# A change to a kernel

A Trainium2 kernel in Tile for eight cores. Each change is traced through the code before it is run; then its result is given, and at the end why.

## The inputs

From the reference program:

~~~python
D_MODEL = 2048
BATCH = 1
SEQ = 256
DEPTH = 1
MEM_LEN = 256
D_MIX = D_MODEL
POOL_WIDTH = D_MIX // 4
POOL_WINDOWS = (2, 4, 8, 16)
POOL_GROUPS = len(POOL_WINDOWS)
POOL_GROUP_DIM = POOL_WIDTH // POOL_GROUPS
MLA_V_DIM = 128
MLA_HEADS = (D_MIX // 2) // MLA_V_DIM
MLA_NOPE_DIM = 128
MLA_ROPE_DIM = 64
MLA_QK_DIM = MLA_NOPE_DIM + MLA_ROPE_DIM
Q_LORA_RANK = 512
KV_LORA_RANK = 256
X_HEADS = 4
X_WIDTH = D_MIX // 4
X_HEAD_DIM = X_WIDTH // X_HEADS
D_FF = 5632
CONV_WIDTH = 3
ROPE_THETA = 10000.0
NORM_EPS = 1e-6
Q_BLOCK = 128
IN_COLS = POOL_WIDTH + Q_LORA_RANK + KV_LORA_RANK + MLA_ROPE_DIM + X_WIDTH
IN_SPLITS = (
    POOL_WIDTH,
    POOL_WIDTH + Q_LORA_RANK,
    POOL_WIDTH + Q_LORA_RANK + KV_LORA_RANK,
    POOL_WIDTH + Q_LORA_RANK + KV_LORA_RANK + MLA_ROPE_DIM,
)
kernel_name = "hybrid_pool_mla_memxattn_convglu"
_drawn_inputs = setup_float32
def setup_float32(seed: int = 0) -> dict:
    key = jax.random.key(0)
    ks = jax.random.split(key, 24)
    f32 = jnp.float32
    L = DEPTH
    def nrm(k, shape, scale):
        return jax.random.normal(k, shape, f32) * scale
    def gain(k, n):
        return 1.0 + 0.02 * jax.random.normal(k, (L, n), f32)
    return {
        "x": nrm(ks[0], (BATCH, SEQ, D_MODEL), 1.0),
        "mem": nrm(ks[1], (BATCH, MEM_LEN, D_MODEL), 1.0),
        "g_mix": gain(ks[2], D_MODEL),
        "w_in": nrm(ks[3], (L, D_MODEL, IN_COLS), D_MODEL ** -0.5),
        "g_q_lat": gain(ks[4], Q_LORA_RANK),
        "w_q_up": nrm(ks[5], (L, Q_LORA_RANK, MLA_HEADS * MLA_QK_DIM), Q_LORA_RANK ** -0.5),
        "g_kv_lat": gain(ks[6], KV_LORA_RANK),
        "w_kv_up": nrm(ks[7], (L, KV_LORA_RANK, MLA_HEADS * (MLA_NOPE_DIM + MLA_V_DIM)), KV_LORA_RANK ** -0.5),
        "g_q_mla": gain(ks[8], MLA_QK_DIM),
        "g_k_mla": gain(ks[9], MLA_QK_DIM),
        "w_pool": nrm(ks[10], (L, POOL_GROUPS, POOL_GROUP_DIM, POOL_GROUP_DIM), POOL_GROUP_DIM ** -0.5),
        "pool_scale": 1.0 + 0.1 * jax.random.normal(ks[11], (L, POOL_WIDTH), f32),
        "g_mem": gain(ks[12], D_MODEL),
        "w_mem_kv": nrm(ks[13], (L, D_MODEL, 2 * X_WIDTH), D_MODEL ** -0.5),
        "g_q_x": gain(ks[14], X_HEAD_DIM),
        "g_k_x": gain(ks[15], X_HEAD_DIM),
        "w_o": nrm(ks[16], (L, D_MIX, D_MODEL), D_MIX ** -0.5),
        "g_ffn": gain(ks[17], D_MODEL),
        "w_gate": nrm(ks[18], (L, D_MODEL, D_FF), D_MODEL ** -0.5),
        "w_up": nrm(ks[19], (L, D_MODEL, D_FF), D_MODEL ** -0.5),
        "conv_w": nrm(ks[20], (L, CONV_WIDTH, D_FF), CONV_WIDTH ** -0.5),
        "conv_b": nrm(ks[21], (L, D_FF), 0.01),
        "w_down": nrm(ks[22], (L, D_FF, D_MODEL), D_FF ** -0.5),
    }
def setup_float32(seed=0):
    import zlib
    import numpy as np
    out = dict(_drawn_inputs(seed))
    spreads = {}
    factors = {'g_mix': 5.477,
     'g_q_lat': 8.0,
     'g_kv_lat': 8.0,
     'g_q_mla': 8.0,
     'g_k_mla': 8.0,
     'g_mem': 8.0,
     'g_q_x': 8.0,
     'g_k_x': 8.0,
     'g_ffn': 4.067,
     'conv_b': 26.708}
    for name, (base, spread) in spreads.items():
        noise = np.random.default_rng([zlib.crc32(name.encode()), seed]).standard_normal(out[name].shape)
        drawn = base * np.exp(spread * noise) if base else spread * noise
        out[name] = __import__('jax').numpy.asarray(drawn.astype(out[name].dtype))
    for name, factor in factors.items():
        out[name] = (out[name] * factor).astype(out[name].dtype)
    return out
def setup_inputs():
    return {k: jnp.asarray(v).astype(jnp.bfloat16) for k, v in setup_float32(0).items()}
~~~

## The kernel

This version passes the check below. Parts that the changes do not touch are left out, as marked.

~~~python
import contextlib
import math
import numpy as np
import ml_dtypes
import concourse.bass as bass
from concourse import mybir
ACT = mybir.ActivationFunctionType
ALU = mybir.AluOpType
AX = mybir.AxisListType
BF = mybir.dt.bfloat16
# ... lines 11 to 16 stand in the diff
    return {
        "w_in": (None, None, a),
        "w_q_up": (None, None, a),
        "w_kv_up": (None, None, a),
        "w_pool": (None, ("core_a", "core_b"), None, "hbm"),
        "pool_scale": (None, a),
        "w_mem_kv": (None, None, a),
        "w_o": (None, None, a),
        "g_ffn": (None, a),
        "w_gate": (None, None, a),
        "w_up": (None, None, a),
        "conv_w": (None, None, a),
        "conv_b": (None, a),
        "w_down": (None, None, a),
    }
def _constants():
    bf = ml_dtypes.bfloat16
    tok = np.arange(256)
    band = np.zeros((4, 256, 256), np.float64)
    for g, w in enumerate((2, 4, 8, 16)):
        for t in range(256):
            lo = max(0, t - w + 1)
            band[g, lo : t + 1, t] += 1.0 / min(t + 1, w)
            band[g, t, t] -= 1.0
# ... lines 41 to 48 left out
    ident = np.eye(128)
    q = np.arange(128)
    mask = np.where(q[None, :] <= q[:, None], 0.0, -1e30)
    cb = np.concatenate([ident, mask], 1)
    iskey = np.array([1.0, 1.0, 0.0, 0.0]).reshape(4, 1, 1) * np.ones((4, 128, 1))
    flag = np.concatenate([iskey, 1.0 - iskey], 2).astype(np.float32)
    band = band.reshape(4, 128, 512)
    return (
# ... lines 57 to 59 left out
        np.ascontiguousarray(cb).astype(bf),
        flag,
    )
def kernel(tc, ins, outs):
# ... lines 64 to 69 left out
    cb_d = nc.inline_tensor(cb_np, "cb_const")
    I = {k: (v[0] if k not in ("w_pool",) else v[0, 0]) for k, v in ins.items()}
    out = outs[0][0]
    with tc.sbuf_pool(name="w", bufs=1) as W, tc.psum_pool(name="ps", bufs=1) as PS:
        nsm = [0]
        early = contextlib.ExitStack()
        EP = early.enter_context(tc.sbuf_pool(name="early", bufs=1))
        def T(shape, dt, name):
            return W.tile(shape, dt, name=name)
        def col(name=None):
            nsm[0] += 1
            return W.tile([128, 1], F32, name=name or f"col{nsm[0]}")
        nc.scalar.preload_act_table_set("natural_log_exp_and_others")
        nhalf = W.tile([128, 4], F32, name="nhalf")
        nc.gpsimd.memset(nhalf[:], -0.5)
        consts = {}
        def const(v):
            if v not in consts:
                consts[v] = W.tile([128, 1], F32, name=f"const{len(consts)}")
                nc.gpsimd.memset(consts[v][:], v)
            return consts[v][:]
        def rsqrt(dst, src, scale, bias):
            nsm[0] += 1
            ln = W.tile([128, src.shape[-1]], F32, name=f"ln{nsm[0]}")
            nc.scalar.activation(
                ln[:], src, ACT.Ln, scale=scale, bias=const(bias) if isinstance(bias, float) else bias
            )
            nc.scalar.activation(dst, ln[:], ACT.Exp, scale=-0.5)
            return ln
        def pst(name, dt=F32):
            return PS.tile([128, 512 if dt == F32 else 1024], dt, tag="t", bufs=4, name=name)
        def psb(name):
            return PS.tile([128, 512], F32, tag="b", bufs=4, name=name)[:, 0:256]
        x_n = EP.tile([128, 2, 2048], BF, name="x_n")
        m_n = EP.tile([128, 2, 2048], BF, name="m_n")
        w_in = EP.tile([128, 16, 232], BF, name="w_in_s")
        cb = T([128, 256], BF, "cb")
        ident = cb[:, 0:128]
        maskb = cb[:, 128:256]
        idh = T([128, 128], F16, "idh")
        gm2 = T([128, 2, 16], BF, "gm2")
        z = T([128, 2, 8, 232], F16, "z")
        z_mine = T([128, 2, 232], F16, "z_mine")
        mkv = T([128, 8, 256], F16, "mkv")
        mkv_mine = T([128, 2, 128], F16, "mkv_mine")
        yA = T([128, 8, 256], BF, "yA")
        yA_mine = T([128, 256], BF, "yA_mine")
        yB = T([128, 8, 256], BF, "yB")
        yB_mine = T([128, 256], BF, "yB_mine")
        hT = [T([128, 8, 256], BF, f"hT{j}") for j in range(2)]
        h_mine = [T([128, 256], BF, f"h_mine{j}") for j in range(2)]
        st = T([128, 8, 2], F32, "st")
        st_mine = T([128, 2], F32, "st_mine")
        aT = [T([128, 8, 256], BF, f"aT{i}") for i in range(5)]
        a_mine = [T([128, 256], BF, f"a_mine{i}") for i in range(6)]
        aT5 = T([128, 4, 256], BF, "aT5")
        oT = hT
        o_mine = [T([128, 256], BF, f"o_mine{t}") for t in range(2)]
# ... lines 128 to 134 stand in the diff
                inc = cc.remote_dma_broadcast_einops(dst, src, remote_sem=s, repeat=repeat, sizes=sizes)
                cc.wait_inc(s, inc, acquire=[acquire])
            def gate(dma, after):
                tc.add_manual_dep(
                    dma.ins, after.ins.name,
                    mybir.DependencyInfo(mybir.DependencyClass.Sync, mybir.DependencyReason.DATA),
                    reason="keep the DMA queues free for the exchange",
                )
            ld = nc.sync.dma_start
# ... lines 144 to 151 stand in the diff
            ld(out=w_in[:, 8:16, :], in_=w_inv[:, 8:16, :])
            ld(out=gm2[:, 1, :], in_=I["g_mem"].rearrange("(p k) -> p k", k=16))
            w_mem = EP.tile([128, 16, 128], BF, name="w_mem")
            ld(out=w_mem[:], in_=I["w_mem_kv"].rearrange("(p k) c -> p k c", k=16))
            ld(out=m_n[:, 0, :], in_=I["mem"][0:128, :])
            gkl = T([128, 2], BF, "gkl")
            ld(out=gkl[:], in_=I["g_kv_lat"].rearrange("(p k) -> p k", k=2))
            wkv = T([128, 2, 256], BF, "wkv")
            ld(out=wkv[:], in_=I["w_kv_up"].rearrange("(p k) c -> p k c", k=2))
            ld(out=m_n[:, 1, :], in_=I["mem"][128:256, :])
            pid_sp = nc.sync.partition_id()
            h_sp = pid_sp // 2
            flag = T([128, 2], F32, "flag")
            ld(out=flag[:], in_=flag_d[bass.ds(h_sp, 1), :, :].rearrange("o p c -> (o p) c"))
            ld(out=stg[44:45, :], in_=ins["g_q_mla"][:, 0:128])
            ld(out=stg[45:46, :], in_=ins["g_k_mla"][:, 0:128])
            ld(out=stg[51:52, 0:64], in_=ins["g_q_mla"][:, 128:192])
            ld(out=stg[51:52, 64:96], in_=ins["g_q_mla"][:, 160:192])
            ld(out=stg[51:52, 96:128], in_=ins["g_q_mla"][:, 128:160])
            ld(out=stg[46:47, :], in_=ins["g_q_x"][:, :])
            ld(out=stg[47:48, :], in_=ins["g_k_x"][:, :])
            pid_pe = nc.tensor.partition_id()
            h_pe = pid_pe // 2
            v_pe = h_pe * 256 + 1024 + (pid_pe % 2) * 64
            onesb = T([128, 1], BF, "onesb")
            nc.gpsimd.memset(onesb[:], 1.0)
            onesf = T([128, 128], F32, "onesf")
            nc.gpsimd.memset(onesf[:], 1.0)
            warm = T([128, 128], BF, "warm")
            nc.vector.memset(warm[:], 0.0)
            pw = psb("pw")
            for n in range(24):
                nc.tensor.matmul(pw[:, 0:128], warm[:], warm[:], start=True, stop=True)
            def transposed(xn, t, nm, gain=None):
                xT = EP.tile([128, 16, 128], BF if gain is None else F16, tag="xT", bufs=2, name=f"{nm}T{t}")
                for half in range(2):
                    ps = pst(f"{nm}tp{t}{half}", BF)
                    for k in range(8):
                        nc.tensor.transpose(ps[:, k * 128 : k * 128 + 128], xn[:, t, half * 8 + k :: 16], ident)
                    hk = slice(half * 8, half * 8 + 8)
                    src = ps.rearrange("p (k t) -> p k t", k=8)
                    if gain is not None:
                        nc.vector.tensor_tensor(
                            xT[:, hk, :], src, gain[:, hk].unsqueeze(2).broadcast_to([128, 8, 128]), ALU.mult
                        )
                    elif half == 0:
                        nc.vector.tensor_copy(xT[:, hk, :], src)
# ... lines 199 to 204 stand in the diff
                ms = col()
                nc.scalar.activation(scr[:], x_n[:, t, :], ACT.Square, scale=16.0 / math.sqrt(2048.0), accum_out=ms[:])
                rs = col()
                rsqrt(rs[:], ms[:], 1.0, 256.0 * EPS)
                rss.append(rs)
# ... lines 210 to 223 stand in the diff
            ldz(wq[:], I["w_q_up"].rearrange("(p k) c -> p k c", k=4))
            gql = T([128, 4], BF, "gql")
            ldz(gql[:], I["g_q_lat"].rearrange("(p k) -> p k", k=4))
            nat = T([128, 2, 2, 64], F16, "nat")
            ldz(nat[:], nat_d[:, :, :, :])
            band = T([128, 512], F16, "band")
            ldz(band[:], band_d[bass.ds(h_sp, 1), :, :].rearrange("o p c -> (o p) c"))
            gkr = T([128, 64], BF, "gkr")
            ldz(gkr[:], ins["g_k_mla"][:, 128:192].broadcast_to([128, 64]))
            cst = T([128, 256], F16, "cst")
            ldz(cst[:], cst_d[:, :])
            ldz(stg[50:51, 0:64], ins["pool_scale"][:, :])
            wpool = T([128, 64], BF, "wpool")
            ldz(wpool[:], I["w_pool"])
            ldz(stg[48:50, :], I["g_ffn"].rearrange("(j p) -> j p", p=128))
            cw = I["conv_w"].rearrange("j c -> (j c)")
            ldz(stg[0:33, 0:64], cw.rearrange("(r c) -> r c", c=64))
            ldz(stg[0:32, 64:128], cw[64:2112].rearrange("(r c) -> r c", c=64))
            ldz(stg[33:44, 0:64], I["conv_b"].rearrange("(r c) -> r c", c=64))
# ... lines 243 to 285 stand in the diff
                for s, nm in ((0, "w_gate"), (1, "w_up")):
# ... lines 287 to 294 stand in the diff
            wqs = T([128, 4, 256], F16, "wqs")
            for k in range(4):
                nc.vector.tensor_scalar(wqs[:, k, 0:192], wq[:, k, :], gql[:, k : k + 1], None, ALU.mult)
            nc.gpsimd.tensor_scalar(wqs[:, :, 192:224], wqs[:, :, 160:192], -1.0, None, ALU.mult)
            nc.gpsimd.tensor_copy(wqs[:, :, 224:256], wqs[:, :, 128:160])
            cg = T([128, 2, 2, 64], F32, "cg")
            nc.gpsimd.tensor_tensor(cg[:], nat[:], gkr[:].unsqueeze(1).unsqueeze(1).broadcast_to([128, 2, 2, 64]), ALU.mult)
            stT = T([128, 52], F32, "stT")
            gqk = col("gqk")
            ggx = col("ggx")
            csg = T([128, 256], F32, "csg")
            def vectors():
                pstg = pst("pstg", BF)
                nc.tensor.transpose(pstg[:, 0:52], stg[0:52, :], cb[0:52, 0:52])
                nc.vector.tensor_copy(stT[:], pstg[:, 0:52])
                nc.vector.tensor_scalar(gqk[:], stT[:, 44:45], stT[:, 45:46], 0.0625, ALU.mult, ALU.mult)
                nc.vector.tensor_tensor(ggx[:], stT[:, 46:47], stT[:, 47:48], ALU.mult)
                nc.vector.tensor_scalar(csg[:], cst[:], stT[:, 51:52], 0.0625, ALU.mult, ALU.mult)
            zf = z.rearrange("p t r c -> p t (r c)")
            qT = T([128, 2, 256], F16, "qT")
            kT = T([128, 2, 256], F16, "kT")
            v_s = T([128, 2, 128], F16, "v_s")
            S192 = 1.0 / math.sqrt(192.0)
            D = [dict() for _ in range(2)]
            def scr2(name):
                return W.tile([128, 512], BF, tag="scr2", bufs=4, name=name)
            def mla_lat(t):
                d, zt = D[t], zf[:, t, :]
                ps = pst(f"ztp{t}", F16)
                for k in range(2):
                    nc.tensor.transpose(ps[:, k * 128 : k * 128 + 128], zt[:, 1024 + k : 1280 : 2], idh[:])
                for k in range(4):
                    nc.tensor.transpose(ps[:, 256 + k * 128 : 384 + k * 128], zt[:, 512 + k : 1024 : 4], idh[:])
                lat = T([128, 6, 128], F16, f"lat{t}")
                nc.vector.tensor_copy(lat[:, 0:2, :], ps[:, 0:256].rearrange("p (k t) -> p k t", k=2))
                msk = col()
                nc.scalar.activation(scr2(f"sk{t}")[:, 0:256], zt[:, 1024:1280], ACT.Square, scale=1.0 / 16.0, accum_out=msk[:])
                nc.vector.tensor_copy(lat[:, 2:6, :], ps[:, 256:768].rearrange("p (k t) -> p k t", k=4))
                msr = col()
                nc.scalar.activation(scr2(f"sr{t}")[:, 0:64], zt[:, 1280:1344], ACT.Square, scale=16.0 * S192, accum_out=msr[:])
                d["skv"], d["ask"], a, d["rea"] = col(), col(), col(), col()
                ln = rsqrt(d["skv"][:], msk[:], 1.0, EPS / 256.0)
                nc.scalar.activation(d["ask"][:], ln[:], ACT.Exp, scale=0.5)
                nc.vector.tensor_scalar(a[:], msk[:], EPS / 256.0, None, ALU.add)
                nc.vector.tensor_scalar(d["rea"][:], msr[:], EPS, a[:], ALU.add, ALU.mult)
                kr = zt[:, 1280:1344]
                ta = T([128, 64], F32, f"ta{t}")
                tb = T([128, 64], F32, f"tb{t}")
                nc.gpsimd.tensor_tensor(ta[:], kr, cg[:, t, 0, :], ALU.mult)
                nc.gpsimd.tensor_tensor(tb[:], kr, cg[:, t, 1, :], ALU.mult)
                kro = d["kro"] = T([128, 64], F32, f"kro{t}")
                nc.gpsimd.tensor_tensor(kro[:, 0:32], ta[:, 0:32], tb[:, 32:64], ALU.subtract)
                nc.gpsimd.tensor_tensor(kro[:, 32:64], ta[:, 32:64], tb[:, 0:32], ALU.add)
                d["lat"] = lat
            def mla_up(t):
                d, zt, lat = D[t], zf[:, t, :], D[t]["lat"]
                pkv = d["pkv"] = psb(f"pkv{t}")
                for k in range(2):
# ... lines 353 to 366 stand in the diff
                        nc.tensor.matmul(
                            pq[:, s * 128 : s * 128 + 128], wqs[:, k, s * 128 : s * 128 + 128], lat[:, 2 + k, :],
                            start=(k == 0), stop=(k == 3),
                        )
                sq = d["sq"] = scr2(f"sq{t}")
# ... lines 372 to 388 stand in the diff
                d["rq"] = col()
                rsqrt(d["rq"][:], pss[:, 0:1], 1.0 / 256.0, d["eq"][:])
            def softmax(d, psc, rq, nk, nm):
                mx = col()
# ... lines 393 to 405 stand in the diff
                psc = psb(f"psc{t}")
                nc.tensor.matmul(psc[:, 0:nk], qT[:, 0, tk], kT[:, 0, 0:nk], start=True, stop=False)
                nc.tensor.matmul(psc[:, 0:nk], qT[:, 1, tk], kT[:, 1, 0:nk], start=False, stop=False)
                nc.tensor.matmul(psc[:, tk], ident, maskb, start=False, stop=True)
                softmax(d, psc, d["rq"][:], nk, str(t))
# ... lines 411 to 426 stand in the diff
                        pd, zf[:, t, bass.ds(h_pe * 128, 128)], band[:, t * 256 : t * 256 + 256], start=(t == 0), stop=(t == 1)
# ... lines 428 to 433 stand in the diff
            mf = mkv.rearrange("p r c -> p (r c)")
            qx = T([128, 256], F16, "qx")
            rqx = T([128, 2], F32, "rqx")
            kx = T([128, 256], F16, "kx")
            pxT = T([128, 2, 256], F16, "pxT")
            M = [dict() for _ in range(2)]
            def mem_q():
                pqx = pst("pqx", F16)
                for t in range(2):
                    nc.tensor.transpose(
                        pqx[:, t * 128 : t * 128 + 128], zf[:, t, bass.ds(h_pe * 128 + 1344, 128)], idh[:]
                    )
                sqx = scr2("sqx")
                nc.scalar.activation(sqx[:, 0:256], pqx[:, 0:256], ACT.Square)
                nc.vector.tensor_scalar(qx[:], pqx[:, 0:256], ggx[:], None, ALU.mult)
                pqs = pst("pqs")
                for n in range(2):
                    nc.tensor.matmul(
                        pqs[:, n : n + 1], sqx[:, n * 128 : n * 128 + 128], onesb[:], start=True, stop=True
                    )
                rsqrt(rqx[:], pqs[:, 0:2], 1.0, 0.5 * EPS)
            def mem_k():
                pkx = pst("pkx", F16)
                for t in range(2):
                    nc.tensor.transpose(pkx[:, t * 128 : t * 128 + 128], mf[:, bass.ds(h_pe * 256 + t * 128, 128)], idh[:])
                nc.vector.tensor_copy(kx[:], pkx[:, 0:256])
            def mem_sc(t):
                psc = psb(f"pscx{t}")
# ... lines 462 to 472 stand in the diff
                for s in range(2):
# ... lines 474 to 502 stand in the diff
            wd = LP.tile([128, 5, 8, 256], BF, name="wd")
            wd5 = LP.tile([128, 4, 256], BF, name="wd5")
            x2 = [T([128, 256], F32, f"x2_{j}") for j in range(2)]
            pst_ = pst("pstat")
            sqs = []
            for j in range(2):
                cj = slice(j * 128, j * 128 + 128)
                po = psb(f"po{j}")
                for t in range(2):
                    nc.tensor.matmul(po[:, t * 128 : t * 128 + 128], xr[:, t, cj], ident, start=(t == 0), stop=False)
                for r in range(8):
                    nc.tensor.matmul(po[:], woB[:, r, cj], yB[:, r, :], start=False, stop=False)
                for r in range(8):
                    nc.tensor.matmul(po[:], woA[:, r, cj], yA[:, r, :], start=False, stop=(r == 7))
                evh = nc.vector.tensor_scalar(h_mine[j][:], po[:], stT[:, 48 + j : 49 + j], None, ALU.mult)
                send(hT[j][:], h_mine[j][:], hT[j][:])
                sq = T([128, 256], BF, f"sqo{j}")
                nc.scalar.activation(sq[:], po[:], ACT.Square)
                sqs.append(sq)
                nc.scalar.activation(x2[j][:], po[:], ACT.Copy)
            for t in range(2):
                for j in range(2):
                    nc.tensor.matmul(
                        pst_[:, t : t + 1], sqs[j][:, t * 128 : t * 128 + 128], onesb[:], start=(j == 0), stop=(j == 1)
# ... lines 527 to 533 stand in the diff
                ldm(wd[:, i], wdv[:, i * 128 : i * 128 + 128, :].rearrange("r p c -> p r c"), after=evh)
            for r in range(8):
                ldm(wd5[r * 16 : r * 16 + 16], wdv[r, 640:704, :].rearrange("(i p) c -> p i c", p=16), after=evh)
            ss = T([128, 2], F32, "ss")
            nc.vector.tensor_reduce(ss[:], st.rearrange("p r t -> p t r"), AX.X, ALU.add)
            mf_ = T([128, 2], F32, "mf_")
            nc.vector.tensor_scalar(mf_[:], ss[:], 1.0 / 2048.0, EPS, ALU.mult, ALU.add)
            rf = T([128, 2], F32, "rf")
            nc.gpsimd.tensor_tensor(rf[:], mf_[:], nhalf[:, 0:2], ALU.pow)
            prb = psb("prb")
            for t in range(2):
                dg = T([128, 128], F32, f"dg{t}")
                nc.vector.tensor_scalar(dg[:], idf[:], rf[:, t : t + 1], None, ALU.mult)
                nc.tensor.matmul(prb[:, t * 128 : t * 128 + 128], onesf[:], dg[:], start=True, stop=True)
            rb = T([128, 256], F32, "rb")
            nc.vector.tensor_copy(rb[:], prb[:])
            x2n = T([128, 2, 256], F32, "x2n")
            for t in range(2):
                pr = psb(f"pr{t}")
                for j in range(2):
# ... lines 554 to 561 stand in the diff
                if i < 5:
                    pg = psb(f"pg{i}")
                    pu = psb(f"pu{i}")
                    for s, p_ in ((0, pg), (1, pu)):
                        for n, (j, r) in enumerate(korder):
                            nc.tensor.matmul(
                                p_[:], wgu[:, 2 * r + j, s, i * 128 : i * 128 + 128], hT[j][:, r, :],
                                start=(n == 0), stop=(n == 15),
# ... lines 570 to 575 stand in the diff
                            pg[:], wl[:, 2 * r + j, :], hT[j][:, r, :], start=(n == 0), stop=(n == 15)
                        )
                    u5 = T([64, 256], F32, "u5")
                    nc.scalar.activation(u5[:], pg[64:128, :], ACT.Copy)
                    pu_ap = u5[:]
                gs = T([128, 258], BF, f"gs{i}")
                nc.gpsimd.memset(gs[:, 0:2], 0.0)
                w_c = [stT[0:np_, 11 * j + 2 * i : 11 * j + 2 * i + 1] for j in range(3)]
                b_c = stT[0:np_, 33 + 2 * i : 34 + 2 * i]
                nc.vector.tensor_tensor(gs[0:np_, 2:258], pg[0:np_, :], rb[0:np_, :], ALU.mult)
                c1 = LP.tile([128, 256], F32, tag="c1", bufs=2, name=f"c1_{i}")
                nc.vector.tensor_scalar(c1[0:np_], gs[0:np_, 2:258], w_c[2], b_c, ALU.mult, ALU.add)
                c2 = LP.tile([128, 256], F32, tag="c2", bufs=2, name=f"c2_{i}")
# ... lines 589 to 614 stand in the diff
~~~

## The check

Each version is built for the chip and then run in the instruction-level simulator with its race detector on. The run must end, and the outputs must be finite and agree with the reference within bounds. A version can fail by a data race, a semaphore race, a deadlock, NaN or inf, wrong values, a read of memory that it has not written, or a refusal by the build. The simulator fills memory that was never written with NaN and refuses most reads of bytes that still belong to an earlier tile. Tile gives a tile its slot at its first write; tiles of one tag take their slots in the order in which the code first writes them, while other ready work may be reordered; a deadlock over slots is found when the kernel is built.

## Change 1, to the kernel above

~~~diff
--- before.py
+++ after.py
@@ -11,6 +11,7 @@
 F32 = mybir.dt.float32
 F16 = mybir.dt.float16
 EPS = 1e-6
+ET = mybir.EngineType
 GROUPS = [list(range(8))]
 def input_shard_spec():
     a = ("core_a", "core_b", "hbm")
@@ -128,7 +129,9 @@
         shared = [z, mkv, yA, yB, *hT, st, *aT, aT5]
         with tc.collective(
             replica_groups=GROUPS, shared_outs=[s[:] for s in shared], sems=16
-        ) as cc:
+        ) as cc, tc.manual_schedule(
+            engines={ET.PE, ET.Activation, ET.DVE, ET.Pool, ET.SP}
+        ):
             sem_it = iter(cc.sems)
             def send(dst, src, acquire, repeat="R p f -> S p R f", sizes=None):
                 s = next(sem_it)
@@ -144,8 +147,8 @@
             stg = T([64, 128], BF, "stg")
             nc.gpsimd.memset(stg[:], 0.0)
             ld(out=x_n[:, 0, :], in_=I["x"][0:128, :])
-            nc.scalar.dma_start(out=cb[:], in_=cb_d[:, :])
-            nc.scalar.dma_start(out=gm2[:, 0, :], in_=I["g_mix"].rearrange("(p k) -> p k", k=16))
+            ld(out=cb[:], in_=cb_d[:, :])
+            ld(out=gm2[:, 0, :], in_=I["g_mix"].rearrange("(p k) -> p k", k=16))
             ld(out=x_n[:, 1, :], in_=I["x"][128:256, :])
             w_inv = I["w_in"].rearrange("(p k) c -> p k c", k=16)
             ld(out=w_in[:, 0:8, :], in_=w_inv[:, 0:8, :])
@@ -199,6 +202,9 @@
                     else:
                         nc.scalar.activation(xT[:, hk, :], src, ACT.Copy)
                 return xT
+            nc.vector.tensor_copy(idh[:], ident)
+            idf = T([128, 128], F32, "idf")
+            nc.vector.tensor_copy(idf[:], ident)
             xTs, rss = [], []
             for t in range(2):
                 scr = EP.tile([128, 2048], BF, tag="scr", bufs=1, name=f"xscr{t}")
@@ -210,14 +216,11 @@
                 xTs.append(transposed(x_n, t, "x", gm2[:, 0, :]))
             evz = []
             for t in range(2):
-                ps = pst(f"zps{t}")
+                ps = psb(f"zps{t}")
                 for k in range(16):
                     nc.tensor.matmul(ps[:, 0:232], xTs[t][:, k, :], w_in[:, k, :], start=(k == 0), stop=(k == 15))
                 evz.append(nc.scalar.activation(z_mine[:, t, :], ps[:, 0:232], ACT.Copy, scale=rss[t][:]))
                 send(z[:, t], z_mine[:, t, :], z[:, t])
-            nc.vector.tensor_copy(idh[:], ident)
-            idf = T([128, 128], F32, "idf")
-            nc.vector.tensor_copy(idf[:], ident)
             def ldz(out, in_):
                 gate(ld(out=out, in_=in_), evz[1])
             wq = T([128, 4, 192], BF, "wq")
@@ -243,43 +246,6 @@
             ldz(stg[33:43, 64:128], I["conv_b"][64:704].rearrange("(r c) -> r c", c=64))
             xr = T([128, 2, 256], BF, "xr")
             ldz(xr[:], I["x"][:, bass.ds(pid_sp * 256, 256)].rearrange("(t p) c -> p t c", p=128))
-            w_memg = EP.tile([128, 16, 128], F16, name="w_memg")
-            for k in range(0, 16, 4):
-                nc.vector.tensor_tensor(
-                    w_memg[:, k : k + 4, :], w_mem[:, k : k + 4, :],
-                    gm2[:, 1, k : k + 4].unsqueeze(2).broadcast_to([128, 4, 128]), ALU.mult,
-                )
-            evm = None
-            for t in range(2):
-                mT = transposed(m_n, t, "m")
-                ps = pst(f"mps{t}")
-                for k in range(16):
-                    nc.tensor.matmul(ps[:, 128:256], mT[:, k, :], mT[:, k, :], start=(k == 0), stop=(k == 15))
-                ms = col()
-                gscr = W.tile([128, 128], F32, name=f"gscr{t}")
-                nc.vector.scalar_tensor_tensor(
-                    gscr[:], ps[:, 128:256], 256.0 / 2048.0, idf[:], ALU.mult, ALU.mult, accum_out=ms[:]
-                )
-                for k in range(16):
-                    nc.tensor.matmul(ps[:, 0:128], mT[:, k, :], w_memg[:, k, :], start=(k == 0), stop=(k == 15))
-                rs = col()
-                rsqrt(rs[:], ms[:], 1.0, 256.0 * EPS)
-                sk = col()
-                kscr = W.tile([128, 128], BF, name=f"kscr{t}")
-                nc.scalar.activation(kscr[:], ps[:, 0:128], ACT.Square, scale=rs[:], accum_out=sk[:])
-                rk = col()
-                rsqrt(rk[:], sk[:], 1.0 / 128.0, EPS / 256.0)
-                fk = col()
-                nc.vector.tensor_scalar(fk[:], rk[:], flag[:, 0:1], flag[:, 1:2], ALU.mult, ALU.add)
-                evm = nc.vector.tensor_scalar(mkv_mine[:, t, :], ps[:, 0:128], rs[:], fk[:], ALU.mult, ALU.mult)
-            send(mkv[:], mkv_mine.rearrange("p t f -> p (t f)"), mkv[:])
-            def ldm(out, in_, after=None):
-                gate(ld(out=out, in_=in_), after or evm)
-            woA = T([128, 8, 256], BF, "woA")
-            woB = T([128, 8, 256], BF, "woB")
-            ldm(woB[:], I["w_o"][512:1536].rearrange("(r p) c -> p r c", p=128))
-            ldm(woA[0:64], I["w_o"][0:512].rearrange("(r p) c -> p r c", p=64))
-            ldm(woA[64:128], I["w_o"][1536:2048].rearrange("(r p) c -> p r c", p=64))
             wgu = T([128, 16, 2, 704], BF, "wgu")
             guc = []
             for c0, c1, kk in ((0, 256, 8), (256, 704, 4)):
@@ -287,8 +253,40 @@
                     src = I[nm].rearrange("(k p) c -> p k c", p=128)
                     for k in range(0, 16, kk):
                         guc.append((wgu[:, k : k + kk, s, c0:c1], src[:, k : k + kk, c0:c1]))
-            ldm(*guc[0])
-            early.close()
+            ldz(*guc[0])
+            w_memg = EP.tile([128, 16, 128], F16, name="w_memg")
+            for k in range(0, 16, 4):
+                nc.vector.tensor_tensor(
+                    w_memg[:, k : k + 4, :], w_mem[:, k : k + 4, :],
+                    gm2[:, 1, k : k + 4].unsqueeze(2).broadcast_to([128, 4, 128]), ALU.mult,
+                )
+            mTs, mrs = [], []
+            mps2 = PS.tile([128, 512], F32, tag="b", bufs=4, name="mps")
+            mps = [mps2[:, 0:256], mps2[:, 256:512]]
+            def mem_gram(t):
+                ps = mps[t]
+                for k in range(16):
+                    nc.tensor.matmul(ps[:, 128:256], mTs[t][:, k, :], mTs[t][:, k, :], start=(k == 0), stop=(k == 15))
+                ms = col()
+                gscr = W.tile([128, 128], F32, name=f"gscr{t}")
+                nc.vector.scalar_tensor_tensor(
+                    gscr[:], ps[:, 128:256], 256.0 / 2048.0, idf[:], ALU.mult, ALU.mult, accum_out=ms[:]
+                )
+                mrs.append((ms, col()))
+            def mem_up(t):
+                for k in range(16):
+                    nc.tensor.matmul(mps[t][:, 0:128], mTs[t][:, k, :], w_memg[:, k, :], start=(k == 0), stop=(k == 15))
+            def mem_norm(t):
+                ps, (ms, rs) = mps[t], mrs[t]
+                rsqrt(rs[:], ms[:], 1.0, 256.0 * EPS)
+                sk, rk, fk = col(), col(), col()
+                kscr = W.tile([128, 128], BF, name=f"kscr{t}")
+                nc.scalar.activation(kscr[:], ps[:, 0:128], ACT.Square, scale=rs[:], accum_out=sk[:])
+                rsqrt(rk[:], sk[:], 1.0 / 128.0, EPS / 256.0)
+                nc.vector.tensor_scalar(fk[:], rk[:], flag[:, 0:1], flag[:, 1:2], ALU.mult, ALU.add)
+                return nc.vector.tensor_scalar(mkv_mine[:, t, :], ps[:, 0:128], rs[:], fk[:], ALU.mult, ALU.mult)
+            mTs.append(transposed(m_n, 0, "m"))
+            mTs.append(transposed(m_n, 1, "m"))
             wkvs = T([128, 2, 256], F16, "wkvs")
             for k in range(2):
                 nc.vector.tensor_scalar(wkvs[:, k, :], wkv[:, k, :], gkl[:, k : k + 1], None, ALU.mult)
@@ -353,14 +351,10 @@
                     nc.tensor.matmul(pkv, lat[:, k, :], wkvs[:, k, :], start=(k == 0), stop=(k == 1))
                 n2 = col()
                 nc.scalar.activation(scr2(f"sn{t}")[:, 0:128], pkv[:, 0:128], ACT.Square, scale=S192, accum_out=n2[:])
-                rkn = col()
-                rsqrt(rkn[:], n2[:], 1.0, d["rea"][:])
-                kn = d["kn"] = T([128, 256], F16, f"kn{t}")
-                nc.vector.tensor_scalar(kn[:, 0:128], pkv[:, 0:128], rkn[:], None, ALU.mult)
-                nc.vector.tensor_scalar(
-                    kn[:, 128:256].rearrange("p (a b) -> p a b", a=2),
-                    d["kro"][:].unsqueeze(1).broadcast_to([128, 2, 64]), rkn[:], d["ask"][:], ALU.mult, ALU.mult,
-                )
+                d["rkn"] = col()
+                rsqrt(d["rkn"][:], n2[:], 1.0, d["rea"][:])
+            def mla_q(t):
+                d, zt, lat = D[t], zf[:, t, :], D[t]["lat"]
                 pq = d["pq"] = psb(f"pq{t}")
                 for s in range(2):
                     for k in range(4):
@@ -372,17 +366,27 @@
                 nc.scalar.activation(sq[:, 0:256], pq, ACT.Square)
                 msq = col()
                 nc.scalar.activation(scr2(f"sql{t}")[:], zt[:, 512:1024], ACT.Square, scale=1.0 / math.sqrt(512.0), accum_out=msq[:])
-                nc.scalar.activation(v_s[:, t, :], pkv[:, 128:256], ACT.Copy, scale=d["skv"][:])
                 d["eq"] = col()
                 nc.vector.tensor_scalar(d["eq"][:], msq[:], EPS / 256.0, 192.0 / 256.0 * EPS, ALU.add, ALU.mult)
+            def mla_k(t):
+                d, tk = D[t], slice(t * 128, t * 128 + 128)
+                rkn = d["rkn"]
+                kn = T([128, 256], F16, f"kn{t}")
+                nc.vector.tensor_scalar(kn[:, 0:128], d["pkv"][:, 0:128], rkn[:], None, ALU.mult)
+                nc.vector.tensor_scalar(
+                    kn[:, 128:256].rearrange("p (a b) -> p a b", a=2),
+                    d["kro"][:].unsqueeze(1).broadcast_to([128, 2, 64]), rkn[:], d["ask"][:], ALU.mult, ALU.mult,
+                )
+                pk = pst(f"pk{t}", F16)
+                for s in range(2):
+                    nc.tensor.transpose(pk[:, s * 128 : s * 128 + 128], kn[:, s * 128 : s * 128 + 128], idh[:])
+                d["pk"] = pk
+                nc.scalar.activation(v_s[:, t, :], d["pkv"][:, 128:256], ACT.Copy, scale=d["skv"][:])
             def mla_qk(t):
                 d, tk = D[t], slice(t * 128, t * 128 + 128)
+                nc.vector.tensor_copy(kT[:, :, tk], d["pk"][:, 0:256].rearrange("p (s t) -> p s t", s=2))
                 nc.vector.tensor_scalar(qT[:, 0, tk], d["pq"][:, 0:128], gqk[:], None, ALU.mult)
                 nc.vector.tensor_tensor(qT[:, 1, tk], d["pq"][:, 128:256], csg[:, tk], ALU.mult)
-                pk = pst(f"pk{t}", F16)
-                for s in range(2):
-                    nc.tensor.transpose(pk[:, s * 128 : s * 128 + 128], d["kn"][:, s * 128 : s * 128 + 128], idh[:])
-                nc.vector.tensor_copy(kT[:, :, tk], pk[:, 0:256].rearrange("p (s t) -> p s t", s=2))
                 pss = pst(f"pss{t}")
                 nc.tensor.matmul(pss[:, 0:1], d["sq"][:, 0:128], onesb[:], start=True, stop=False)
                 nc.tensor.matmul(pss[:, 0:1], d["sq"][0:64, 128:256], onesb[0:64], start=False, stop=True)
@@ -393,13 +397,17 @@
                 nc.vector.reduce_max(mx[:], psc[:, 0:nk], AX.X)
                 nb = col()
                 nc.vector.tensor_scalar(nb[:], mx[:], rq, -1.0, ALU.mult, ALU.mult)
-                pe = T([128, 256], F16, f"pe{nm}")
-                sm = col()
-                nc.scalar.activation(pe[:, 0:nk], psc[:, 0:nk], ACT.Exp, bias=nb[:], scale=rq, accum_out=sm[:])
+                d["pe"] = T([128, 256], F16, f"pe{nm}")
+                d["sm"] = col()
+                nc.scalar.activation(d["pe"][:, 0:nk], psc[:, 0:nk], ACT.Exp, bias=nb[:], scale=rq, accum_out=d["sm"][:])
+            def probs(d, nk, nm):
                 rc = col()
-                nc.vector.reciprocal(rc[:], sm[:])
-                pn = d["pn"] = T([128, 256], F16, f"pn{nm}")
-                nc.vector.tensor_scalar(pn[:, 0:nk], pe[:, 0:nk], rc[:], None, ALU.mult)
+                nc.vector.reciprocal(rc[:], d["sm"][:])
+                pn = T([128, 256], F16, f"pn{nm}")
+                nc.vector.tensor_scalar(pn[:, 0:nk], d["pe"][:, 0:nk], rc[:], None, ALU.mult)
+                pp = d["pp"] = pst(f"pp{nm}", F16)
+                for s in range(nk // 128):
+                    nc.tensor.transpose(pp[:, s * 128 : s * 128 + 128], pn[:, s * 128 : s * 128 + 128], idh[:])
             def mla_sc(t):
                 d, tk = D[t], slice(t * 128, t * 128 + 128)
                 nk = (t + 1) * 128
@@ -411,16 +419,13 @@
             def mla_pv(t):
                 d, tk = D[t], slice(t * 128, t * 128 + 128)
                 nk = (t + 1) * 128
-                pp = pst(f"pp{t}", F16)
-                for s in range(t + 1):
-                    nc.tensor.transpose(pp[:, s * 128 : s * 128 + 128], d["pn"][:, s * 128 : s * 128 + 128], idh[:])
                 pT = T([128, 2, 128], F16, f"pT{t}")
-                nc.vector.tensor_copy(pT[:, 0 : t + 1, :], pp[:, 0:nk].rearrange("p (s t) -> p s t", t=128))
+                nc.vector.tensor_copy(pT[:, 0 : t + 1, :], d["pp"][:, 0:nk].rearrange("p (s t) -> p s t", t=128))
                 py = psb(f"py{t}")
                 for s in range(t + 1):
                     nc.tensor.matmul(py[:, 0:128], v_s[:, s, :], pT[:, s, :], start=(s == 0), stop=(s == t))
                 return nc.scalar.activation(yB_mine[:, tk], py[:, 0:128], ACT.Copy)
-            def pool():
+            def pool_a():
                 pd = psb("pd")
                 for t in range(2):
                     nc.tensor.matmul(
@@ -428,6 +433,8 @@
                     )
                 dT = T([128, 256], BF, "dT")
                 nc.scalar.activation(dT[:], pd, ACT.Copy)
+                return dT
+            def pool_b(dT):
                 pyp = psb("pyp")
                 nc.tensor.matmul(pyp[0:64, :], wpool[:], dT[:], start=True, stop=True)
                 nc.vector.tensor_scalar(yA_mine[0:64, :], pyp[0:64, :], stT[0:64, 50:51], 16.0, ALU.mult, ALU.mult)
@@ -462,11 +469,8 @@
                 nc.tensor.matmul(psc, qx[:, t * 128 : t * 128 + 128], kx[:], start=True, stop=True)
                 softmax(M[t], psc, rqx[:, t : t + 1], 256, f"x{t}")
             def mem_p(t):
-                pp = pst(f"ppx{t}", F16)
-                for s in range(2):
-                    nc.tensor.transpose(pp[:, s * 128 : s * 128 + 128], M[t]["pn"][:, s * 128 : s * 128 + 128], idh[:])
                 nc.vector.tensor_copy(
-                    pxT[:, :, t * 128 : t * 128 + 128], pp[:, 0:256].rearrange("p (s t) -> p s t", s=2)
+                    pxT[:, :, t * 128 : t * 128 + 128], M[t]["pp"][:, 0:256].rearrange("p (s t) -> p s t", s=2)
                 )
             def mem_v():
                 pym = psb("pym")
@@ -474,29 +478,53 @@
                     nc.tensor.matmul(pym[0:64, :], mf[:, bass.ds(v_pe + s * 128, 64)], pxT[:, s, :], start=(s == 0), stop=(s == 1))
                 return nc.scalar.activation(yA_mine[64:128, :], pym[0:64, :], ACT.Copy, scale=16.0)
             mla_lat(0)
+            mem_gram(0)
+            mla_up(0)
+            mem_up(0)
             mla_lat(1)
+            mem_gram(1)
+            mla_q(0)
+            mla_up(1)
+            mem_norm(0)
+            mla_k(0)
+            mem_up(1)
+            mla_q(1)
             vectors()
-            mla_up(0)
-            mla_up(1)
+            mla_k(1)
+            evm = mem_norm(1)
+            send(mkv[:], mkv_mine.rearrange("p t f -> p (t f)"), mkv[:])
+            early.close()
             mla_qk(0)
             mla_sc(0)
             mla_qk(1)
             mla_sc(1)
             mem_q()
+            probs(D[0], 128, "0")
+            dT = pool_a()
             mla_pv(0)
-            pool()
+            probs(D[1], 256, "1")
+            pool_b(dT)
+            mem_k()
             evb = mla_pv(1)
             send(yB[:], yB_mine[:], yB[:])
-            mem_k()
             mem_sc(0)
             mem_sc(1)
+            probs(M[0], 256, "x0")
             mem_p(0)
+            probs(M[1], 256, "x1")
             mem_p(1)
             eva = mem_v()
             send(yA[:], yA_mine[:], yA[:])
-            with tc.issue_after(eva.ins):
-                nc.scalar.preload_act_table_set("silu_and_others")
-            for g in guc[1:3]:
+            nc.scalar.preload_act_table_set("silu_and_others")
+            def ldm(out, in_, after=None):
+                gate(ld(out=out, in_=in_), after or evm)
+            woA = T([128, 8, 256], BF, "woA")
+            woB = T([128, 8, 256], BF, "woB")
+            ldm(woB[:], I["w_o"][512:1536].rearrange("(r p) c -> p r c", p=128))
+            ldm(woA[0:64], I["w_o"][0:512].rearrange("(r p) c -> p r c", p=64))
+            ldm(woA[64:128], I["w_o"][1536:2048].rearrange("(r p) c -> p r c", p=64))
+            ldm(*guc[1])
+            for g in guc[2:4]:
                 ldm(*g, after=eva)
             late = contextlib.ExitStack()
             LP = late.enter_context(tc.sbuf_pool(name="late", bufs=1, reuse_waits="tile"))
@@ -527,7 +555,7 @@
                     )
             nc.vector.tensor_copy(st_mine[:], pst_[:, 0:2])
             send(st[:], st_mine[:], st[:])
-            for g in guc[3:]:
+            for g in guc[4:]:
                 ldm(*g, after=evh)
             wdv = I["w_down"].rearrange("(r f) c -> r f c", r=8)
             for i in range(5):
@@ -554,8 +582,6 @@
                     nc.tensor.transpose(pr[:, j * 128 : j * 128 + 128], x2[j][:, t * 128 : t * 128 + 128], idf[:])
                 nc.vector.tensor_copy(x2n[:, t, :], pr[:])
             wl = LP.tile([128, 16, 128], BF, name="wl")
-            for s in range(2):
-                nc.vector.tensor_copy(wl[:, :, s * 64 : s * 64 + 64], wgu[:, :, s, 640:704])
             korder = [(j, r) for j in range(2) for r in range(8)]
             for i in range(6):
                 np_ = 128 if i < 5 else 64
@@ -570,6 +596,8 @@
                             )
                     pu_ap = pu[:]
                 else:
+                    for s in range(2):
+                        nc.vector.tensor_copy(wl[:, :, s * 64 : s * 64 + 64], wgu[:, :, s, 640:704])
                     pg = psb(f"pg{i}")
                     for n, (j, r) in enumerate(korder):
                         nc.tensor.matmul(
@@ -589,26 +617,27 @@
                 nc.vector.scalar_tensor_tensor(c2[0:np_], gs[0:np_, 1:257], w_c[1], c1[0:np_], ALU.mult, ALU.add)
                 c3 = LP.tile([128, 256], F32, tag="c3", bufs=2, name=f"c3_{i}")
                 nc.vector.scalar_tensor_tensor(c3[0:np_], gs[0:np_, 0:256], w_c[0], c2[0:np_], ALU.mult, ALU.add)
-                sl = LP.tile([128, 256], F32, tag="sl", bufs=2, name=f"sl{i}")
+                sl = LP.tile([128, 256], BF, tag="sl", bufs=2, name=f"sl{i}")
                 nc.scalar.activation(sl[0:np_], c3[0:np_], ACT.Silu)
-                sr = LP.tile([128, 256], F32, tag="sr", bufs=2, name=f"sr{i}")
-                nc.gpsimd.tensor_tensor(sr[0:np_], sl[0:np_], rb[0:np_, :], ALU.mult)
-                nc.vector.tensor_tensor(a_mine[i][0:np_, :], pu_ap, sr[0:np_], ALU.mult)
+                sr = LP.tile([128, 256], BF, tag="sr", bufs=2, name=f"sr{i}")
+                nc.vector.tensor_tensor(sr[0:np_], pu_ap, rb[0:np_, :], ALU.mult)
+                nc.vector.tensor_tensor(a_mine[i][0:np_, :], sl[0:np_], sr[0:np_], ALU.mult)
                 if i < 5:
                     send(aT[i][:], a_mine[i][:], aT[i][:])
                 else:
                     send(aT5[:], a_mine[i][0:64, :], aT5[:], "R (i p) f -> S (R p) i f", {"i": 4})
+            pdn = [psb(f"pdn{t}") for t in range(2)]
+            for i in range(5):
+                for t in range(2):
+                    for r in range(8):
+                        nc.tensor.matmul(
+                            pdn[t], aT[i][:, r, t * 128 : t * 128 + 128], wd[:, i, r, :], start=(i == 0 and r == 0), stop=False
+                        )
             for t in range(2):
                 tk = slice(t * 128, t * 128 + 128)
-                po = psb(f"pdn{t}")
-                n = 0
-                for i in range(5):
-                    for r in range(8):
-                        nc.tensor.matmul(po[:], aT[i][:, r, tk], wd[:, i, r, :], start=(n == 0), stop=False)
-                        n += 1
                 for i in range(4):
-                    nc.tensor.matmul(po[:], aT5[:, i, tk], wd5[:, i, :], start=False, stop=(i == 3))
-                nc.vector.tensor_tensor(o_mine[t][:], po[:], x2n[:, t, :], ALU.add)
+                    nc.tensor.matmul(pdn[t], aT5[:, i, tk], wd5[:, i, :], start=False, stop=(i == 3))
+                nc.vector.tensor_tensor(o_mine[t][:], pdn[t], x2n[:, t, :], ALU.add)
                 send(oT[t][:], o_mine[t][:], oT[t][:])
                 nc.sync.dma_start(out=out[tk, :], in_=oT[t].rearrange("p r c -> p (r c)"))
             late.close()
~~~

### Trace

1. Inventory, in the diff's order.
- `ET = mybir.EngineType` and `tc.manual_schedule(engines={PE, Activation, DVE, Pool, SP})`: order on all five engines.
- Loads of `cb` and `gm2[:, 0, :]` move from the scalar queue to sync.
- `idh` and `idf` are written before the x loop.
- `zps` moves from PSUM tag `t` to `b`.
- The memory branch splits into `mem_gram`, `mem_up`, `mem_norm`, with one `b` tile `mps2` for both halves; `guc[0]` loads earlier.
- `mla_up` splits off `mla_q` and `mla_k`; softmax splits off `probs`; `pool` splits in two.
- New call order; `early.close()`, `ldm`, `woA`, `woB` move; `guc` slices shift.
- The `wl` copy moves to i == 5; `sl` and `sr` become bf16, `sr` moves to DVE; the `pdn` loops interleave.

2. Does program order add a cycle between engines? Each manual dependency names an instruction already issued: `evz[1]` before `ldz`, `evm` and `eva` before `ldm`, `evh` set in the `po` loop before its use. Reads printed after the move follow their writes. With backward data edges only, taking the code in textual order is a valid execution. Eight cores run the same text, so a wait for z0 needs only sends that stand at or before that wait. What remains is waiting for slots.

3. Tag `b`, four slots, by first write: `pw`, `zps0`, `zps1`, `mps2`, `pkv0`, `pq0`, `pkv1`, `pq1`. `pw` has no reader; `zps0` and `zps1` end at the `evz` activations. `mps2` starts in `mem_gram(0)` and lasts to `mem_norm(1)`. With `pkv0`, `pq0` and `pkv1` that makes four live tiles at `mla_up(1)`. The next is `pq1` in `mla_q(1)`: is anything free? `mla_k(0)` stands before it, and its last read of `pkv0` is the ACT copy into `v_s[:, 0, :]`. That ACT copy needs `skv`, already made, and stands before the ACT Square of `pq1`. So `pq1` takes the slot of `pkv0`.

4. That count assumes a slot taken from those free. A strict rotation would give `pq1` the slot of `mps2`, whose last reader follows `pq1`'s own reader on ACT: a cycle. Tile's slots come from a free pool, chosen at the first write, so rotation is not the rule and the freed slot is used. Further on: `mla_k(1)` ends `pkv1`, `mem_norm(1)` ends `mps2`, the two qT writes end `pq0`; `psc0`, `psc1`, `pd`, `py0`, `pyp`, `py1`, `pscx0`, `pscx1`, `pym` each meet at most three live ones.

5. Tag `t`: x uses four tiles, m four, each evacuated inside `transposed`; then `ztp0`, `ztp1`, `pk0`, `pstg`, `pk1`, `pss0`. `pk0` and `pk1` live until the kT copies in `mla_qk`. At `pss0` the live ones are `pk0`, `pk1` and itself, since `pstg` is copied to `stT` in `vectors`. `pp0` is written by `probs` and read by `mla_pv(0)` before `probs(D[1])`. Four slots suffice.

6. `scr2`, four slots: `sk0`, `sr0`, `sn0`, `sk1`, `sr1`, `sq0`, `sql0`, `sn1`, `sq1`, `sql1`, `sqx`. Only `sq0` and `sq1`, until the `pss` matmuls, and `sqx`, until the `pqs` matmuls, are held. At `sql1` two other slots hold finished ACT scratch. EP tag `xT` has two: mT0 follows the last `zps0` matmul on xT0, mT1 the last `zps1`; both mT stay live with no third request.

7. `mps2` is 512 fp32, one bank of 2048 bytes, with four groups at columns 128:256, 0:128, 384:512, 256:384. Can one group's start spoil another? The Trainium skill's PSUM page says that `first_mm` clears bits over the bank but not the data, and harms a group only if that group is still open. On PE the order is gram(0) k=0, middle k=8, k=15 stop; up(0); gram(1); up(1): each closes before the next opens. Finished columns keep their data for DVE and ACT.

8. Bank conflict on `mps2`: `mem_norm(0)` on ACT and DVE reads columns 0:128 while PE heads for `mem_up(1)` in that bank. Tile's bank tracker orders any pair from two engines on one bank of a tensor, different columns included. `mem_up(1)` therefore waits for the printed reads of `mem_norm(0)`, all earlier in the text. Neither a race nor a cycle arises.

9. Names and moved reads. `idf` feeds `gscr`; it is copied from `ident` after the cb load. `mrs[t]` is appended in `mem_gram(t)` before `mem_norm(t)`. `d["rkn"]` comes from `mla_up` and is read in `mla_k`; `d["pq"]`, `d["sq"]`, `d["eq"]` from `mla_q` before `mla_qk`; `d["pk"]` from `mla_k`. `vectors` fills `gqk` and `csg` before `mla_qk(0)`. `M[t]["pp"]` comes from `probs` before `mem_p(t)`, and `mem_k` precedes `mem_sc(0)`. `v_s` halves 0 and 1 are written before `mla_pv`. Each reader finds its writer.

10. Weights: `guc` has 2·2 + 2·4 = 12 entries. Loads are 0, 1, 2:4, 4:, so every entry is loaded once, and before `wl` and the gate matmuls in the text. `wl` writes columns 0:64 and 64:128 at i == 5, ahead of the matmul that reads `wl`.

11. `early.close()` now follows the last use of `mTs` and `w_memg`, which is `mem_up(1)`. `late` opens afterwards with `reuse_waits="tile"`, so its loads wait for old readers. Late bytes shrink because `sl` and `sr` halve; W's large tiles are unchanged.

12. Activation tables: Ln runs last in `mem_q` and Exp last in the softmaxes, both before `eva`. `preload_act_table_set` follows `eva` in ACT's program order, which replaces `issue_after`. Visible later functions are Square, Copy and Silu; `rf` uses Pool's `pow`. The removed wrapper thus leaves no unordered load.

13. FFN: `sr = pu * rb` has one PSUM input on DVE, legal; for i == 5 `u5` lies in SBUF on partitions 0 to 63, as does `rb[0:64]`. Moving `sr` off Pool is necessary because Pool has no PSUM access. Algebra is unchanged: silu · pu · rb. Two extra bf16 roundings, each near 2^-9 relative, precede an output already bf16; the bounds are not printed, yet this is small.

14. `pdn0` and `pdn1` are open together. They are two live tiles of `b`, hence two banks, so `start` at i=0, r=0 clears only its own. For i=0, 2 and 4 the flags stay `stop=False`; the close is aT5's i == 3. 40 + 4 matmuls each, as before.

15. `oT` is `hT`: could a peer's output land while hT is still read? A core sends `o_mine` only after aT5 from all cores, and a peer sends `a_mine[5]` after its last hT matmul on in-order PE. The dependency through aT5 remains in the final loop.

16. Weighing: no fault was met. The riskiest new access is the first write of `pq1` with `mps2` held across it; the `v_s` copy in `mla_k(0)` releases `pkv0` and closes it. Residual doubts are how manual scheduling picks slots and on which engine the collective waits sit. The forecast is that the version will pass.

Verdict before the run: it passes the check (chance of passing: 77 in 100).

### Result

The version passed the check.

## Why change 1 passed

A near version deadlocked:

~~~text
concourse.bass_interp.DeadlockException: Deadlock detected!
Tile pkv1_553 (needed by I-554, InstMatmult from kernel.py::350) is waiting for a slot of tag 'b' of pool 'ps' (bufs=4); all of that tag's slots are held by mps0_436, mps1_516, pkv0_457, pq0_537.
If the tiles on a line above must be live at the same time, raise bufs= for their tag or give some of them another tag.
Core 0, ins I-555, InstMatmult from kernel.py::350 deadlocked waiting for instruction I-554, InstMatmult from kernel.py::350 to start in instruction I-555
Core 0, ins I-558, InstActivation from kernel.py::352 deadlocked waiting for instruction I-555, InstMatmult from kernel.py::350 to complete in instruction I-558
[cut]
~~~

From that version to this one:

~~~diff
--- before.py
+++ after.py
@@ -261,8 +261,9 @@
                     gm2[:, 1, k : k + 4].unsqueeze(2).broadcast_to([128, 4, 128]), ALU.mult,
                 )
-            mTs, mps, mrs, mfk = [], [], [], []
+            mTs, mrs = [], []
+            mps2 = PS.tile([128, 512], F32, tag="b", bufs=4, name="mps")
+            mps = [mps2[:, 0:256], mps2[:, 256:512]]
             def mem_gram(t):
-                ps = psb(f"mps{t}")
-                mps.append(ps)
+                ps = mps[t]
                 for k in range(16):
                     nc.tensor.matmul(ps[:, 128:256], mTs[t][:, k, :], mTs[t][:, k, :], start=(k == 0), stop=(k == 15))
~~~

The tightest place is tag `b`, `bufs=4`. The rule, from the code and the message, is that a tile needs a free slot at its first write. Under `tc.manual_schedule` each engine keeps program order, so an instruction that frees a slot must not stand behind the one that waits for it.

In the near version `mem_gram(t)` called `psb(f"mps{t}")`. By `mla_up(1)` the tag held `mps0`, `mps1`, `pkv0` and `pq0`, the four tiles in the message, and `pkv1` was a fifth. `mps0` is freed by `mem_norm(0)` and `pkv0` by `mla_k(0)`, both called after `mla_up(1)`. The `mem_norm(0)` activations and the `v_s` copy of `mla_k(0)` stand on ScalarE behind I-558, which waits for the matmul I-555, which waits for I-554, which waits for the slot. `mps1` also needs `mem_up(1)`, later on TensorE.

Here `mps2 = PS.tile([128, 512], F32, tag="b", bufs=4, name="mps")` puts both halves in one 2 KiB bank and one slot. `pkv1` is then the fourth live tile, and `pq1` takes the slot that `mla_k(0)` frees. Sharing the bank is sound because TensorE closes each of the four accumulation groups before the next starts: by the PSUM page of the Trainium skill, `first_mm` clears bits, not data.

On a chip. No chip run of this version is shown, and a pass in the simulator leaves that open.

The trace in hindsight. The forecast was right. Step 3 decided it: it counted four live tiles at `mla_up(1)` and gave `pq1` the slot of `pkv0`. Steps 7 and 8 closed the bank that the two halves share.

Step 5 counts one tile more than it must in "At `pss0` the live ones are `pk0`, `pk1` and itself": in `mla_qk(0)` the kT copy, the last read of `pk0`, stands before the `pss0` matmuls, so only `pk1` and `pss0` must be live there.

The pass settles step 4's doubt: the rotation it feared would have deadlocked, and the build ended. The doubt about collective waits in step 16 closes too: `cc.wait_inc` by default holds no engine.

To carry over. When a change fixes the order on all engines and interleaves two chains that share a PSUM tag, count the tiles live at each first write, and check that whatever frees a slot stands before the instruction that needs it on every engine.
